# A change to a kernel

A Trainium2 kernel in Tile. Each change is traced through the code before it is run; then its result is given, and at the end why.

## The inputs

From the reference program:

~~~python
D_MODEL = 1024
BATCH = 1
SEQ = 1024
DEPTH = 2
HEAD_DIM = 64
ROT_DIM = HEAD_DIM // 4
ROPE_THETA = 500000.0
A_HEADS = (D_MODEL // 2) // (2 * HEAD_DIM)
B_HEADS = (D_MODEL // 2) // HEAD_DIM
KV_LORA = D_MODEL // 4
IDX_HEADS = 4
IDX_DIM = 64
TOPK_MAX = 256
QBLOCK = 128
C_WIDTH = D_MODEL // 2
CONV_W = 3
POOL_WINDOWS = (2, 4, 8, 16)
POOL_WIDTH = D_MODEL // 2
POOL_GROUP = POOL_WIDTH // len(POOL_WINDOWS)
MEM_LEN = 256
X_HEADS = 4
X_HEAD_DIM = D_MODEL // 8
D_FF = 4 * D_MODEL
EPS = 1e-6
N_EVEN = (DEPTH + 1) // 2
N_ODD = DEPTH // 2
EVEN_SPLITS = (A_HEADS * 2 * HEAD_DIM, A_HEADS * 2 * HEAD_DIM, A_HEADS * 2 * HEAD_DIM,
               B_HEADS * HEAD_DIM, KV_LORA, IDX_HEADS * IDX_DIM, IDX_DIM, IDX_HEADS)
EVEN_IN = sum(EVEN_SPLITS)
ODD_SPLITS = (C_WIDTH, C_WIDTH, C_WIDTH, POOL_WIDTH)
ODD_IN = sum(ODD_SPLITS)
kernel_name = 'hybrid_diff_dsa_conv_pool_trunk'
~~~

The reference program's inputs, by name, type and shape:

~~~text
x: float32 [1, 1024, 1024]
mem: float32 [1, 256, 1024]
positions: int32 [1, 1024]
g_mix: float32 [2, 1024]
g_xattn: float32 [2, 1024]
g_mem: float32 [2, 1024]
g_mlp: float32 [2, 1024]
wq_x: float32 [2, 1024, 512]
wkv_x: float32 [2, 1024, 1024]
gq_x: float32 [2, 128]
gk_x: float32 [2, 128]
wo_x: float32 [2, 512, 1024]
w_up: float32 [2, 1024, 4096]
w_down: float32 [2, 4096, 1024]
w_in_e: float32 [1, 1024, 2628]
gq_a: float32 [1, 64]
gk_a: float32 [1, 64]
lam_q1: float32 [1, 64]
lam_k1: float32 [1, 64]
lam_q2: float32 [1, 64]
lam_k2: float32 [1, 64]
g_sub_a: float32 [1, 128]
g_kv_b: float32 [1, 256]
w_kv_up_b: float32 [1, 256, 1024]
gq_b: float32 [1, 64]
gk_b: float32 [1, 64]
g_kidx: float32 [1, 64]
w_out_e: float32 [1, 1024, 1024]
w_in_o: float32 [1, 1024, 2048]
conv_w: float32 [1, 3, 512]
w_pool: float32 [1, 4, 128, 128]
pool_scale: float32 [1, 512]
w_out_o: float32 [1, 1024, 1024]
~~~

## The kernel

This version passes the check below. Parts that the changes do not touch are left out, as marked.

~~~python
from contextlib import ExitStack
import numpy as np
import concourse.bass as bass
import concourse.tile as tile
from concourse import mybir
from concourse.masks import make_identity
F32 = mybir.dt.float32
F32R = mybir.dt.float32r
BF = mybir.dt.bfloat16
I32 = mybir.dt.int32
AF = mybir.ActivationFunctionType
ALU = mybir.AluOpType
# ... lines 13 to 15 left out
P = 128
D = 1024
S = 1024
NC = D // P
NT = S // P
HW_ = 512
EPS = 1e-6
TOPK = 256
NEG = -1e30
# ... lines 25 to 27 left out
EXT = [max(256, (t + 1) * P) for t in range(NT)]
EOFF = [sum(EXT[:t]) for t in range(NT + 1)]
SOFF = [sum(EXT[2:t]) for t in range(2, NT + 1)]
def drain(gen):
    for _ in gen:
        pass
def weave(side, filler, each=None):
    owed = 0.0
    for want in side:
        owed += want if each is None else each
        while owed > 0:
            v = next(filler, None)
            if v is None:
                break
            owed -= v
def body(tc, x, mem, positions, g_mix, g_xattn, g_mem, g_mlp, wq_x, wkv_x, gq_x, gk_x,
         wo_x, w_up, w_down, w_in_e, gq_a, gk_a, lam_q1, lam_k1, lam_q2, lam_k2,
         g_sub_a, g_kv_b, w_kv_up_b, gq_b, gk_b, g_kidx, w_out_e, w_in_o, conv_w,
# ... lines 46 to 48 left out
    V = nc.vector
    G = nc.gpsimd
    dbg = dbg or {}
    def tap(name, ap):
        if name in dbg:
            nc.gpsimd.dma_start(dbg[name], ap)
    top = ExitStack()
    def pool(name, space=None, st=top, bufs=1, **kw):
        if space is not None:
            kw["space"] = space
        return st.enter_context(tc.tile_pool(name=name, bufs=bufs, **kw))
    cp = pool("const")
    dr = pool("dram", DRAM)
    auxp = pool("aux")
    def aux(name, dt=F32):
        return auxp.tile([P, 1040], dt, name=name, tag="aux", bufs=8)
    nc.scalar.preload_act_table_set("natural_log_exp_and_others")
    ident = cp.tile([P, P], F32, name="ident")
    make_identity(nc, ident)
    ones_d = cp.tile([P, P], F32, name="ones_d")
    G.memset(ones_d, 1.0 / D)
    ones_h = cp.tile([P, P], F32, name="ones_h")
    G.memset(ones_h, 1.0 / P)
    epst = cp.tile([P, 1], F32, name="epst")
    G.memset(epst, EPS)
    grow = cp.tile([P, P], F32, name="grow")
    G.memset(grow, 0.0)
    gat = {}
    row = 0
    for nm, ap in (("g_mix", g_mix), ("g_xattn", g_xattn), ("g_mem", g_mem), ("g_mlp", g_mlp),
                   ("conv_w", conv_w.rearrange("o i c -> (o i) c")), ("pool_scale", pool_scale),
# ... lines 80 to 86 stand in the diff
    def gc(nm, i):
        j = gat[nm] + i
        return gcol[:, j:j + 1]
    def split(src, H, L, scale=None, E=None):
        if scale is None:
            act(H, src, AF.Copy)
            (E or V).tensor_sub(L, src, H.bitcast(F32))
        else:
            act(H, src, AF.Copy, scale=scale)
            V.scalar_tensor_tensor(L, src, scale, H.bitcast(F32), op0=ALU.mult, op1=ALU.subtract)
    def zero(o, like):
        V.tensor_scalar(o, like, BIG, 0.0, op0=ALU.is_gt, op1=ALU.mult)
    def mm3(ps, a, b, first, last):
        (aH, aL), (bH, bL) = a, b
        nc.tensor.matmul(ps, aH, bH, start=first, stop=False)
        nc.tensor.matmul(ps, aH, bL, start=False, stop=False)
        nc.tensor.matmul(ps, aL, bH, start=False, stop=last)
    def newton(o, v, y, t, eps):
        V.scalar_tensor_tensor(t, v, eps, y, op0=ALU.add, op1=ALU.mult)
        V.scalar_tensor_tensor(t, t, -0.5, y, op0=ALU.mult, op1=ALU.mult)
        V.scalar_tensor_tensor(o, t, 1.5, y, op0=ALU.add, op1=ALU.mult)
    def rsqrt(o, ms, y, t, scale=1.0):
        if scale != 1.0:
            V.tensor_scalar(ms, ms, scale, None, op0=ALU.mult)
        act(y, ms, AF.Ln, bias=epst)
        act(y, y, AF.Exp, scale=-0.5)
        newton(o, ms, y, t, EPS)
    xTd = dr.tile([NC, P, S], F32, name="xTd")
    qkvd = dr.tile([S, 8, 3, P], F32, name="qkvd")
    mkvd = dr.tile([2, 2, P, 1024], F32, name="mkvd")
    def mk_w(st, n):
        wp = pool("wp", st=st, reuse_waits="tile")
        def wunit(src, a, b, name, E=None, HL=None):
            raw = wp.tile([P, 1024], F32, name=name + "r", tag="wr", bufs=2)
            nc.sync.dma_start(raw[:, :a * b].rearrange("p (a b) -> p a b", a=a), src)
            if HL is None:
                HL = (wp.tile([P, 1024], F32R, name=name + "h", tag="wh", bufs=n),
                      wp.tile([P, 1024], F32R, name=name + "l", tag="wl", bufs=n))
            H, L = HL
            split(raw[:, :a * b], H[:, :a * b], L[:, :a * b], E=E)
            return (H[:, :a * b].rearrange("p (a b) -> p a b", a=a),
                    L[:, :a * b].rearrange("p (a b) -> p a b", a=a))
        return wunit
    def kcols(w, c0, n):
        return w.rearrange("(c p) n -> p c n", p=P)[:, :, c0:c0 + n]
    att = ExitStack()
    ap_ = pool("att", st=att)
    bias = ap_.tile([P, EOFF[NT]], BF, name="bias")
    fq = ap_.tile([P, NT, 16], F32, name="fq")
# ... lines 136 to 144 stand in the diff
                    channel_multiplier=1)
    G.memset(tri[:, P:], NEG)
    V.tensor_copy(bias[:, 0:256], tri)
    G.memset(bias[:, 256:384], 0.0)
    V.tensor_copy(bias[:, 384:512], tri[:, :P])
    p1 = ExitStack()
    lp = pool("p1", st=p1)
    opp = pool("op1", st=p1)
    psp = pool("ps1", PSUM, st=p1)
    wunit = mk_w(p1, 4)
    def mm(name):
        return psp.tile([P, 512], F32, name=name, tag="mm", bufs=8)
    def op(name):
        return opp.tile([P, HW_], F32R, name=name, tag="op", bufs=32)
    def tmp(name, dt=F32):
# ... lines 160 to 173 stand in the diff
    ssq = sm("ssq", [P, NT])
    r = sm("r", [P, NT])
    r16 = sm("r16", [P, NT])
    ry = sm("ry", [P, NT])
    rt = sm("rt", [P, NT])
    xg = [[None] * NC for _ in range(2)]
    def prep_x(hf):
        for c in range(NC):
            ps = mm("xtp")
            for i in range(4):
                nc.tensor.transpose(ps[:, i * P:(i + 1) * P], xs[4 * hf + i][:, c * P:(c + 1) * P], ident)
            H, L = op("xgH"), op("xgL")
            split(ps, H, L, gc("g_mix", c))
            xg[hf][c] = (H, L)
            xc = tmp("xc")
            if c % 2:
                V.tensor_copy(xc, ps)
# ... lines 191 to 197 stand in the diff
            act(jk, xs[t][:, :D], AF.Square, accum_out=ssq[:, t:t + 1])
# ... lines 199 to 206 stand in the diff
    nc.scalar.dma_start(posi, positions.rearrange("o (t p) -> p (o t)", p=P))
    posf = sm("posf", [P, NT])
    V.tensor_copy(posf, posi)
    ang = lp.tile([P, NT, 8], F32, name="ang", tag="qky", bufs=4)
    for i in range(8):
        V.tensor_scalar(ang[:, :, i], posf, INV[i], None, op0=ALU.mult)
    nn = lp.tile([P, NT, 8], F32, name="nn", tag="qky", bufs=4)
    rr = lp.tile([P, NT, 8], F32, name="rr", tag="qky", bufs=4)
    c1, c2 = 6.25, 17.0 / 512.0
    rest = 2 * np.pi - c1 - c2
    c3 = float(np.round(rest * 2 ** 22) / 2 ** 22)
    c4 = float(np.float32(rest - c3))
    MAGIC = 12582912.0
    V.tensor_scalar(nn, ang, float(1 / (2 * np.pi)), None, op0=ALU.mult)
    V.tensor_scalar(nn, nn, MAGIC, None, op0=ALU.add)
    V.tensor_scalar(nn, nn, MAGIC, None, op0=ALU.subtract)
    for cc, src in ((c1, ang), (c2, rr), (c3, rr), (c4, rr)):
        V.scalar_tensor_tensor(rr, nn, -cc, src, op0=ALU.mult, op1=ALU.add)
    V.tensor_scalar(rr, rr, 0.5, None, op0=ALU.mult)
    r2 = lp.tile([P, NT, 8], F32, name="r2", tag="qky", bufs=4)
    V.tensor_mul(r2, rr, rr)
    def horner(o, cs):
        V.tensor_scalar(o, r2, cs[-1], cs[-2], op0=ALU.mult, op1=ALU.add)
        for cc in cs[-3::-1]:
            V.tensor_mul(o, o, r2)
            V.tensor_scalar(o, o, cc, None, op0=ALU.add)
    fac = [1.0]
    for i in range(1, 16):
        fac.append(fac[-1] * i)
# ... lines 236 to 238 left out
    V.scalar_tensor_tensor(sinT, nn, 2.0, rr, op0=ALU.mult, op1=ALU.mult)
    V.scalar_tensor_tensor(cosT, nn, -2.0, nn, op0=ALU.mult, op1=ALU.mult)
    V.tensor_scalar(cosT, cosT, 1.0, None, op0=ALU.add)
    def grow_bc(ap, n, nm, **kw):
        t_ = lp.tile([P, n], F32, name=nm, **kw)
        nc.scalar.dma_start(t_, ap.to_broadcast([P, n]))
        return t_
    gqa = grow_bc(gq_a, 64, "gqa")
    gka = grow_bc(gk_a, 64, "gka")
    gqb = grow_bc(gq_b, 64, "gqb")
    gkb = grow_bc(gk_b, 64, "gkb")
    gki = grow_bc(g_kidx, 64, "gki")
    l1 = grow_bc(lam_q1, 64, "l1", tag="qky", bufs=4)
    l2 = grow_bc(lam_k1, 64, "l2", tag="qky", bufs=4)
    l3 = grow_bc(lam_q2, 64, "l3", tag="qky", bufs=4)
    l4 = grow_bc(lam_k2, 64, "l4", tag="qky", bufs=4)
    le = sm("le", [P, 2])
    V.tensor_mul(l1, l1, l2)
    V.tensor_mul(l3, l3, l4)
    V.tensor_reduce(le[:, 0:1], l1, axis=AX.X, op=ALU.add)
    V.tensor_reduce(le[:, 1:2], l3, axis=AX.X, op=ALU.add)
# ... lines 260 to 299 stand in the diff
    kiT = aux("kiT", F32R)
    def idx_fin(hf):
        sl = slice(4 * hf, 4 * hf + 4)
        kiv = idxs[:, sl, 256:320]
        ksq = tmp("ksq")[:, :256].rearrange("p (a b) -> p a b", a=4)
        act(ksq, kiv, AF.Square)
        V.tensor_reduce(ki_ms[:, sl], ksq, axis=AX.X, op=ALU.add)
        rsqrt(kf[:, sl], ki_ms[:, sl], ry[:, sl], rt[:, sl], 1.0 / 64)
        V.tensor_mul(kiv, kiv, kf[:, sl, None].to_broadcast([P, 4, 64]))
        V.tensor_mul(kiv, kiv, gki[:, None, :].to_broadcast([P, 4, 64]))
        rope(V, idxs[:, sl, :320].rearrange("p t (h e) -> p t h e", e=64), 4 * hf, 4, 5, "i")
        act(kis[:, sl, :64], kiv, AF.Copy)
        V.tensor_sub(kis[:, sl, 64:], kiv, kis[:, sl, :64].bitcast(F32))
    def kit(hf):
        ps = mm("kitp")
# ... lines 315 to 329 stand in the diff
    NS = NT - 2
    cnt = sm("cnt", [P, NS])
    krow = sm("krow", [P, NS])
    sgn = sm("sgn", [P, NS])
    kext = sm("kext", [P, NS])
    bits = lp.tile([P, NS], I32, name="bits")
    cand = lp.tile([P, NS], I32, name="cand")
    keep = lp.tile([P, NS], I32, name="keep")
    need = sm("need", [P, NS])
    xthr = sm("xthr", [P, NS])
    G.memset(bits, 0)
    for i in range(NS):
        G.memset(kext[:, i:i + 1], float(EXT[i + 2] - TOPK + 1 - TOPK))
    def jnk():
        return lp.tile([P, 1024], BF, name="junk", tag="junk", bufs=1)
    DV = [i for i in range(NS) if i % 2]
    AC = [i for i in range(NS) if i % 2 == 0]
    COL = {i: k for k, i in enumerate(DV + AC)}
    ND = len(DV)
    jact = lp.tile([P, 896], BF, name="jact")
    kact = sm("kact", [P, NS])
    def topk():
        qTs = {}
        def q_prep(t):
            qs = lp.tile([P, 4, 192], F32R, name="qis", tag="qis", bufs=2)
            qv = idxs[:, t, :256].rearrange("p (h e) -> p h e", h=4)
            act(qs[:, :, 0:64], qv, AF.Copy)
            V.tensor_sub(qs[:, :, 64:128], qv, qs[:, :, 0:64].bitcast(F32))
            act(qs[:, :, 128:192], qv, AF.Copy)
            qTs[t] = (qs, aux("qiT", F32R))
        def q_tr(t):
            qs, qT = qTs[t]
            for j in range(2):
                ps = mm("qitp")
# ... lines 364 to 367 left out
                else:
                    act(qT[:, j * 512:(j + 1) * 512], ps, AF.Copy)
        q_prep(2)
        q_prep(3)
        yield 1.
        kit(1)
        q_tr(2)
        yield 1.
        for t in range(2, NT):
            i = t - 2
            qs, qT = qTs[t]
            ext = EXT[t]
            for k0 in range(0, ext, 512):
                kn = min(512, ext - k0)
                m0 = min(k0, ext - 256) if kn < 256 else k0
                mn = max(kn, 256)
                dst = iview(t)[:, k0:k0 + kn]
                for h in range(4):
                    ps = mm("isc")
# ... lines 387 to 389 left out
                    rl = tmp("rl")
                    act(rl[:, :kn], ps[:, k0 - m0:k0 - m0 + kn], AF.Relu)
                    wi = idxs[:, t, 320 + h:321 + h]
                    if h == 0:
                        V.tensor_scalar(dst, rl[:, :kn], wi, None, op0=ALU.mult)
                    else:
                        V.scalar_tensor_tensor(dst, rl[:, :kn], wi, dst, op0=ALU.mult, op1=ALU.add)
                    if h == 1 and k0 == 0:
# ... lines 398 to 401 left out
                    yield 0.6
            dg = iview(t)[:, t * P:(t + 1) * P]
            G.affine_select(dg, dg, pattern=[[-1, P]], compare_op=ALU.is_ge, fill=-BIG / 3, base=0,
                            channel_multiplier=1)
        tap("isc", isc)
        yield 1.
        for i in range(NS):
            c = COL[i]
            V.tensor_scalar(jnk()[:, :EXT[i + 2]], iview(i + 2), 0.0, None, op0=ALU.is_ge, op1=ALU.add,
                            accum_out=cnt[:, c:c + 1])
            G.memset(kext[:, c:c + 1], float(EXT[i + 2] - 2 * TOPK + 1))
            G.memset(kact[:, c:c + 1], float(EXT[i + 2] + 1))
            yield 1.
        V.tensor_scalar(sgn, cnt, float(TOPK), None, op0=ALU.is_lt)
        V.tensor_mul(krow, sgn, kext)
        V.tensor_scalar(krow, krow, float(TOPK), None, op0=ALU.add)
        V.tensor_scalar(sgn, sgn, -2.0, 1.0, op0=ALU.mult, op1=ALU.add)
        V.scalar_tensor_tensor(kact, krow, -2.0, kact, op0=ALU.mult, op1=ALU.add)
        for i in range(NS):
            c = COL[i]
            E = G if i % 2 else V
            E.tensor_scalar(iview(i + 2), iview(i + 2), sgn[:, c:c + 1], 1.0, op0=ALU.mult, op1=ALU.mult)
            yield 0.6
        for b in range(30, -1, -1):
            V.tensor_scalar(cand, bits, 1 << b, None, op0=ALU.bitwise_or)
            cf_ = cand.bitcast(F32)
            for i in AC:
                c = COL[i]
                act(jact[:, :EXT[i + 2]], iview(i + 2), AF.Sign, scale=-1.0, bias=cf_[:, c:c + 1],
                    accum_out=cnt[:, c:c + 1])
            for i in DV:
                c = COL[i]
                V.tensor_scalar(jnk()[:, :EXT[i + 2]], iview(i + 2), cf_[:, c:c + 1], None,
                                op0=ALU.is_ge, op1=ALU.add, accum_out=cnt[:, c:c + 1])
            yield 4.2
            V.tensor_tensor(keep[:, :ND], cnt[:, :ND], krow[:, :ND], op=ALU.is_ge)
            V.tensor_tensor(keep[:, ND:], cnt[:, ND:], kact[:, ND:], op=ALU.is_le)
            V.copy_predicated(bits, keep, cand)
        thr = bits.bitcast(F32)
        for i in AC:
            c = COL[i]
            t = i + 2
            ext = EXT[t]
            far = aux("far")[:, :ext]
            V.tensor_scalar(far, iview(t), thr[:, c:c + 1], BIG, op0=ALU.is_lt, op1=ALU.mult)
            V.tensor_tensor_reduce(far, far, iview(t), op0=ALU.add, op1=ALU.min, scale=1.0, scalar=BIG,
                                   accum_out=xthr[:, c:c + 1])
            yield 1.5
        V.tensor_copy(xthr[:, :ND], thr[:, :ND])
        V.tensor_mul(xthr, xthr, sgn)
        for i in range(NS):
            t = i + 2
            c = COL[i]
            ext = EXT[t]
            v = iview(t)
            E = G if i % 2 else V
            E.tensor_scalar(v, v, sgn[:, c:c + 1], 1.0, op0=ALU.mult, op1=ALU.mult)
            yield 0.6
        for i in range(NS):
            t = i + 2
            c = COL[i]
# ... lines 463 to 480 stand in the diff
        return lambda E: [wunit(kcols(w_in_e[0], c0, 256)[:, 4 * i:4 * i + 4, :], 4, 256, name, E) for i in range(2)]
    def proj(w, name, evac):
        for t in range(NT):
            hf, i = divmod(t, 4)
            sl = slice(i * P, (i + 1) * P)
            ps = mm(name)[:, :256]
            for c in range(NC):
                H, L = xg[hf][c]
                wH, wL = w[c // 4]
                mm3(ps, (H[:, sl], L[:, sl]), (wH[:, c % 4, :], wL[:, c % 4, :]), c == 0, c == NC - 1)
            evac(ps, t)
            yield 2.6
    my = sm("my", [P, NT, 4])
    mt = sm("mt", [P, NT, 4])
    mf = sm("mf", [P, NT, 4])
    def qk_block(mmf, g, j, tabs, h0, scl):
        def run(w):
            ms = lp.tile([P, NT, 4], F32, name="msq", tag="msq", bufs=2)
# ... lines 499 to 508 stand in the diff
                rope(G, y[:, None, :, :], t, 1, 4, "q")
                nc.sync.dma_start(qkvd[t * P:(t + 1) * P, h0 // 2:h0 // 2 + 2, j, :],
                                    y.rearrange("p (a b) e -> p a (b e)", a=2))
# ... lines 512 to 539 stand in the diff
        todo = []
        def ck_tr():
            t, ck = todo.pop(0)
            ps2 = mm("cktp")
            for j in range(2):
                nc.tensor.transpose(ps2[:, j * P:(j + 1) * P], ck[:, j * P:(j + 1) * P], ident)
            for j in range(2):
# ... lines 547 to 569 stand in the diff
            for t in range(NT):
                sl = slice(t * P, (t + 1) * P)
                ps = mm("pkv")[:, :256]
                for j in range(2):
                    mm3(ps, (ckT[j][0][:, sl], ckT[j][1][:, sl]), tuple(z[:, c0:c0 + 256] for z in kvw[j]),
                        j == 0, j == 1)
                evac(ps, t)
                yield 0.65
        return f
    mnat = []
    def mem_load():
        for i in range(2):
            mt_ = aux(f"mem{i}")
            nc.sync.dma_start(mt_[:, :D], mem[0, i * P:(i + 1) * P, :])
            act(jnk(), mt_[:, :D], AF.Square, accum_out=cms[:, i:i + 1])
            mnat.append(mt_)
        rsqrt(cf[:, 0:2], cms[:, 0:2], cy[:, 0:2], ct[:, 0:2], 1.0 / D)
        for i in range(2):
            V.tensor_scalar(mnat[i][:, :D], mnat[i][:, :D], cf[:, i:i + 1], None, op0=ALU.mult)
    mos = [[], []]
    def mem_tr(l):
        mo = mos[l]
        big = [(aux("mH", F32R), aux("mL", F32R)) for _ in range(2)]
        for c in range(0, NC, 2):
            ps = mm("memtp")
            for d_ in range(2):
                for i in range(2):
                    nc.tensor.transpose(ps[:, (2 * d_ + i) * P:(2 * d_ + i + 1) * P],
                                        mnat[i][:, (c + d_) * P:(c + d_ + 1) * P], ident)
            H, L = big[c // 4]
            for d_ in range(2):
                s_ = slice(256 * d_, 256 * d_ + 256)
                o_ = slice(256 * ((c + d_) % 4), 256 * ((c + d_) % 4) + 256)
                split(ps[:, s_], H[:, o_], L[:, o_], gc("g_mem", l * NC + c + d_))
                mo.append((H[:, o_], L[:, o_]))
    def w_mk(l, h):
        return lambda E: wunit(kcols(wkv_x[l], h * P, P), NC, P, "wk", E)
    def w_mv(l, n):
        return lambda E: [wunit(kcols(wkv_x[l], 512 + n * 256, 256)[:, 4 * i:4 * i + 4, :], 4, 256, "wv", E)
                          for i in range(2)]
    mtail = []
# ... lines 611 to 617 stand in the diff
            for c in range(NC):
                mm3(ps, (w[0][:, c, :], w[1][:, c, :]), mo[c], c == 0, c == NC - 1)
            kk = lp.tile([P, 256], F32, name="mkk", tag="qky", bufs=4)
            sq = lp.tile([P, 256], F32, name="mks", tag="qky", bufs=4)
            act(kk, ps, AF.Copy)
            act(sq, ps, AF.Square)
            def tail():
                pm = mm("mkm")[:, :256]
                nc.tensor.matmul(pm, ones_h, sq, start=True, stop=True)
                y = tmp("mky")[:, :256]
                t2 = tmp("mkt")[:, :256]
                rsqrt(sq, pm, y, t2)
                V.scalar_tensor_tensor(kk, kk, gc("gk_x", l), sq, op0=ALU.mult, op1=ALU.mult)
                nc.sync.dma_start(mkvd[l, 0, :, h * 256:(h + 1) * 256], kk)
            while mtail:
                mtail.pop(0)()
            mtail.append(tail)
            yield 2.6
        return run
    def mv_block(l, n):
        def run(w):
            while mtail:
                mtail.pop(0)()
            if n == 1 and l == 0:
                mem_tr(1)
            mo = mos[l]
            for i in range(2):
                ps = mm("mv")[:, :256]
                for c in range(NC):
                    H, L = mo[c]
                    sl = slice(i * P, (i + 1) * P)
                    mm3(ps, (H[:, sl], L[:, sl]), (w[c // 4][0][:, c % 4, :], w[c // 4][1][:, c % 4, :]),
                        c == 0, c == NC - 1)
                vv = tmp("mvv")[:, :256]
                act(vv, ps, AF.Copy)
                nc.sync.dma_start(mkvd[l, 1, :, i * 512 + n * 256:i * 512 + (n + 1) * 256], vv)
                yield 2.6
        return run
    QT = [(fq, 0.125), (nfq, -0.125)]
# ... lines 657 to 697 stand in the diff
    p2 = ExitStack()
    up = pool("p2", st=p2, reuse_waits="tile")
    psp2 = pool("ps2", PSUM, st=p2, reuse_waits="tile")
    def pm2(name):
        return psp2.tile([P, 512], F32, name=name, tag="mm", bufs=4)
# ... lines 703 to 708 stand in the diff
    pairs_ = iter([(u, pr) for u in range(8) for pr in range(4)])
    def load():
        u, pr = next(pairs_, (None, None))
        if u is not None:
            tk = up.tile([P, 2, 3, P], F32, name="tok", tag="tok", bufs=3)
            nc.sync.dma_start(tk.rearrange("p t j e -> p t (j e)"),
                              qkvd[pr * 256:(pr + 1) * 256, u].rearrange("(t p) j e -> p t (j e)", p=P))
            toks.append(tk)
    load()
    load()
    def prep(u):
        U = units[u] = {}
        U["kq"] = [up.tile([P, 2, S], F32R, name=nm, tag=nm, bufs=2) for nm in ("kqH", "kqL")]
        U["v"] = up.tile([P, NT, 2, P], F32R, name="v", tag="v", bufs=2)
        vH, vL = [U["v"][:, :, i, :] if u < 4 else U["v"][:, :, :, 64 * i:64 * i + 64] for i in range(2)]
        for pr in range(4):
            tk = toks.pop(0)
            load()
            kv = tk[:, :, 1, :].rearrange("p t (h e) -> p t h e", h=2)
            G.tensor_mul(kv, kv, fk[:, 2 * pr:2 * pr + 2, 2 * u:2 * u + 2][:, :, :, None].to_broadcast([P, 2, 2, 64]))
            vv = tk[:, :, 2, :] if u < 4 else tk[:, :, 2, :].rearrange("p t (h e) -> p t h e", h=2)
            ts_ = slice(2 * pr, 2 * pr + 2)
            act(vH[:, ts_], vv, AF.Copy)
            G.tensor_sub(vL[:, ts_], vv, vH[:, ts_].bitcast(F32))
            yield
# ... lines 734 to 738 left out
            yield
    steps = [(u, t) for u in range(8) for t in (range(NT) if u < 7 else (6, 7, 4, 5, 2, 3, 0, 1))]
    st_ = {}
    def scores(i):
        u, t = steps[i]
        ext = EXT[t]
        T = st_[i] = dict(p=[])
        for nm in ("mx", "nb", "su"):
            T[nm] = up.tile([P, 2], F32, name=nm, tag=nm, bufs=4)
        kq = units[u]["kq"]
        T["p"] = [up.tile([P, 1024], F32, name="p", tag="p", bufs=9) for c in range(2)]
        mx2 = up.tile([P, 2], F32, name="mx2", tag="mx2", bufs=2) if ext > 512 else None
        for k0 in range(0, ext, 512):
            kn = min(512, ext - k0)
            ps = psp2.tile([P, 2, 512], F32, name="lg", tag="lg", bufs=2)
            for n, (a, b) in enumerate(((0, 0), (0, 1), (1, 0))):
                for c in range(2):
                    cs = slice(64 * c, 64 * c + 64)
                    nc.tensor.matmul(ps[:, c, :kn], kq[a][cs, 1, t * P:t * P + P], kq[b][cs, 0, k0:k0 + kn],
                                     start=n == 0, stop=n == 2)
            m0 = EOFF[t] + k0 if u >= 4 else S - t * P + k0
            mask = (bias if u >= 4 else caus)[:, m0:m0 + kn]
            for c in range(2):
                V.tensor_tensor_reduce(T["p"][c][:, k0:k0 + kn], ps[:, c, :kn], mask, op0=ALU.add, op1=ALU.max,
                                       scale=1.0, scalar=-3e38, accum_out=(mx2 if k0 else T["mx"])[:, c:c + 1])
# ... lines 764 to 766 left out
    def exps(i):
        u, t = steps[i]
        T, ext = st_[i], EXT[t]
        for c in range(2):
            hd = 2 * u + c
            act(T["p"][c][:, :ext], T["p"][c][:, :ext], AF.Exp, bias=T["nb"][:, c:c + 1], scale=fq[:, t, hd:hd + 1],
                accum_out=T["su"][:, c:c + 1])
    def norms(i):
        u, t = steps[i]
        T, ext = st_[i], EXT[t]
        ri = T["su"]
        p0, p1_ = T["p"]
        if u < 4:
            dg = DG.setdefault((u, t // 2), None) if t % 2 else up.tile([P, 2, P], F32, name="dg", tag="dg", bufs=3)
# ... lines 781 to 783 left out
            G.tensor_scalar(dg[:, t % 2, :], ident, ri[:, 0:1], ri[:, 0:1], op0=ALU.mult, op1=ALU.mult)
# ... lines 785 to 793 left out
    def combine(i):
        u, t = steps[i]
        T, ext = st_[i], EXT[t]
# ... lines 797 to 815 left out
        ps = pm2("ptp")
# ... lines 817 to 821 left out
    def values(i):
# ... lines 823 to 847 left out
        if isA:
            scr = up.tile([P, 3, 256], F32, name="scr", tag="scr", bufs=2)
            sq, y, t2 = scr[:, 0, :], scr[:, 1, :], scr[:, 2, :]
# ... lines 851 to 866 left out
    drain(prep(0))
# ... lines 868 to 883 left out
        for h, k0 in gs[:nh_]:
# ... lines 885 to 889 left out
        for h, k0 in gs[nh_:]:
# ... lines 891 to 900 left out
    wunit = mk_w(top, 4)
# ... lines 902 to 905 left out
    def mm(name):
        return psp3.tile([P, 512], F32, name=name, tag="mm", bufs=8)
    def op(name):
        return opp3.tile([P, HW_], F32R, name=name, tag="op", bufs=32)
    def tmp(name, dt=F32):
        return lp3.tile([P, 512], dt, name=name, tag="tmp", bufs=6)
# ... lines 912 to 915 left out
    class Stage:
# ... lines 917 to 921 left out
        def chunk(self, hf, c):
            src = xT[c][:, hs[hf]]
            H, L = op("xgH"), op("xgL")
# ... lines 925 to 929 left out
            else:
                sq = tmp("sq")
# ... lines 932 to 967 left out
    def mix_split(hf, c):
        H, L = op("mxH"), op("mxL")
# ... lines 970 to 980 left out
    for c, _ in enumerate(wout(0)):
        mix_split(1, c)
        x_load(1, c)
    drain(wout(1))
    for c in range(NC):
        tap(f"xa{c}", xT[c])
    def cross(l, s, nxt):
        ph = ExitStack()
        xp_ = pool(f"cross{l}", st=ph)
        scale = float(P) ** -0.5
# ... lines 991 to 997 left out
        def queries():
# ... lines 999 to 1008 left out
            for hf in range(2):
                for h in range(4):
# ... lines 1011 to 1014 left out
                    HL = aux("qHL", F32R)
                    q = tmp("q")
                    V.tensor_mul(q, ps, rb)
                    sq = tmp("qsq")
# ... lines 1019 to 1026 left out
        def soft(hf):
            prs = {}
            PT = {}
            def A(t):
# ... lines 1031 to 1034 left out
                for hp in range(2):
                    ps = mm("xlg")
                    for i in range(2):
                        h = 2 * hp + i
                        H, L = qn[hf][h]
# ... lines 1040 to 1046 left out
                for hp in range(2):
                    pr = op("xp").bitcast(F32)
                    for i in range(2):
                        h = 2 * hp + i
                        act(pr[:, i * 256:(i + 1) * 256], lgs[hp][:, i * 256:(i + 1) * 256], AF.Exp,
                            bias=mx[:, h:h + 1], scale=scale, accum_out=su[:, h:h + 1])
                    prs[t].append(pr)
                V.reciprocal(su, su)
                for hp in range(2):
                    pv = prs[t][hp].rearrange("p (h k) -> p h k", h=2)
# ... lines 1057 to 1097 left out
        for _ in range(5):
            next(Q)
        weave(soft(0), Q)
        drain(Q)
# ... lines 1102 to 1104 left out
        drain(W)
        ph.close()
        drain(wo(1))
    def pairs(ngroup, first, nxt, last=None):
# ... lines 1109 to 1124 left out
    def mlp(l, s, nxt):
        def first(g):
            w = [wunit(kcols(w_up[l], g * 256 + i * P, P), NC, P, "wu") for i in range(2)]
            ops = [[None, None], [None, None]]
            for hf in range(2):
                for i in range(2):
# ... lines 1131 to 1136 left out
                    HL = aux("uHL", F32R)
# ... lines 1138 to 1151 left out
    G.iota(rec, pattern=[[1, 16]], base=1, channel_multiplier=0, allow_small_or_imprecise_dtypes=True)
# ... lines 1153 to 1158 left out
        for hf in range(2):
# ... lines 1160 to 1163 left out
    def conv_chunk(j):
# ... lines 1165 to 1169 left out
        def e2(hf, ps):
            sl = u[:, 16 + hf * 512:528 + hf * 512]
# ... lines 1172 to 1177 left out
        def e3(hf, ps):
# ... lines 1179 to 1186 left out
            HL = aux("cHL", F32R)
# ... lines 1188 to 1191 left out
    def pool_chunk(g):
# ... lines 1193 to 1202 left out
        for st in range(g + 1):
            sh = 1 << st
# ... lines 1205 to 1216 left out
        for hf in range(2):
            HL = aux("pHL", F32R)
# ... lines 1219 to 1247 left out
        ps = mm("fin")
# ... lines 1249 to 1260 left out
def kernel(**inputs):
# ... lines 1262 to 1265 left out
    for name in _INS:
        a = np.ascontiguousarray(inputs[name])
        arrays[f"in_{name}_dram"] = a
        args.append(nc.dram_tensor(f"in_{name}_dram", a.shape, mybir.dt.from_np(a.dtype), kind="ExternalInput").ap())
    args.append(nc.dram_tensor("out_0_dram", (1, S, D), F32, kind="ExternalOutput").ap())
# ... lines 1271 to 1274 left out
~~~

## The check

Each version is built for the chip and then run in the instruction-level simulator with its race detector on. The run must end, and the outputs must be finite and agree with the reference within bounds. A version can fail by a data race, a semaphore race, a deadlock, NaN or inf, wrong values, a read of memory that it has not written, or a refusal by the build. The simulator fills memory that was never written with NaN and refuses most reads of bytes that still belong to an earlier tile. Tile gives a tile its slot at its first write; tiles of one tag take their slots in the order in which the code first writes them, while other ready work may be reordered; a deadlock over slots is found when the kernel is built. The race detector takes semaphore waits and drains, with what follows from them, as order. Queue order serves between TensorE's matmuls and transposes, except in the row-tile case below; on another engine it does not order a compute instruction's write after an earlier compute instruction's read, whatever the distance. It also counts as data races, when nothing orders them, two engines on one PSUM bank and 32-partition quadrant, reads included; two matmuls from different row tiles of one tiling mode into one bank and quadrant; and two Pool instructions in which different Q7 cores both read or both write the same 16 partitions, the cores being counted from each operand's start partition. A wait on an engine's compute instruction covers its earlier compute instructions. Most reads of SBUF or PSUM bytes last written under another tensor's name are refused, padding included.

## Change 1, to the kernel above

~~~diff
--- before.py
+++ after.py
@@ -80,7 +80,7 @@
                    ("gq_x", gq_x), ("gk_x", gk_x), ("g_kv_b", g_kv_b), ("g_sub_a", g_sub_a)):
         v = ap.rearrange("l (c p) -> (l c) p", p=P)
         n = v.shape[0]
-        nc.gpsimd.dma_start(grow[row:row + n, :], v)
+        (nc.gpsimd if len(gat) % 2 else nc.scalar).dma_start(grow[row:row + n, :], v)
         gat[nm] = row
         row += n
     gcol = cp.tile([P, P], F32, name="gcol")
@@ -136,9 +136,6 @@
     nfq = ap_.tile([P, NT, 16], F32, name="nfq")
     fk = ap_.tile([P, NT, 16], F32, name="fk")
     lam = ap_.tile([P, 1], F32, name="lam")
-    gsub = ap_.tile([P, 1], F32, name="gsub")
-    eps_1 = ap_.tile([P, P], F32, name="eps_1")
-    G.memset(eps_1, EPS)
     tri = ap_.tile([P, 256], BF, name="tri")
     G.memset(tri, 0.0)
     G.affine_select(tri[:, :P], tri[:, :P], pattern=[[-1, P]], compare_op=ALU.is_ge, fill=NEG, base=0,
@@ -160,14 +157,19 @@
         return lp.tile([P, 512], dt, name=name, tag="tmp", bufs=4)
     def sm(name, shape):
         return lp.tile(shape, F32, name=name, tag=name)
-    xs = []
-    for t in range(NT):
-        xt = aux(f"x{t}")
-        nc.sync.dma_start(xt[:, :D], x[0, t * P:(t + 1) * P, :])
-        xs.append(xt)
-        if t == 3:
-            widx = [wunit(kcols(w_in_e[0], 2304, 324)[:, k0:k1, :], k1 - k0, 324, "wi", V)
-                    for k0, k1 in ((0, 3), (3, 6), (6, 8))]
+    xs = [aux(f"x{t}") for t in range(NT)]
+    def x_in(t, a, b):
+        nc.sync.dma_start(xs[t][:, a:b], x[0, t * P:(t + 1) * P, a:b])
+    widx = []
+    def widx_in(k0, k1):
+        widx.append(wunit(kcols(w_in_e[0], 2304, 324)[:, k0:k1, :], k1 - k0, 324, "wi", V))
+    for t in range(4):
+        x_in(t, 0, HW_)
+    widx_in(0, 3)
+    for t in range(4):
+        x_in(t, HW_, D)
+    widx_in(3, 6)
+    widx_in(6, 8)
     pg = mm("pg")
     nc.tensor.transpose(pg[:, :P], grow, ident)
     V.tensor_copy(gcol, pg[:, :P])
@@ -191,7 +193,7 @@
             else:
                 act(xc, ps, AF.Copy)
             nc.sync.dma_start(xTd[c, :, hf * HW_:(hf + 1) * HW_], xc)
-            yield 0.5
+            yield 0.9
     def stat_x(hf):
         for t in range(4 * hf, 4 * hf + 4):
             jk = lp.tile([P, 1024], BF, name="junk", tag="junk", bufs=1)
@@ -199,8 +201,42 @@
         sl = slice(4 * hf, 4 * hf + 4)
         rsqrt(r[:, sl], ssq[:, sl], ry[:, sl], rt[:, sl], 1.0 / D)
         V.tensor_scalar(r16[:, sl], r[:, sl], 1.0 / 16.0, None, op0=ALU.mult)
-    drain(prep_x(0))
-    stat_x(0)
+    idxs = lp.tile([P, NT, 324], F32, name="idxs")
+    def idx_proj(hf, prep):
+        ps = [mm("pidx") for _ in range(4)]
+        for c in range(NC):
+            next(prep)
+            H, L = xg[hf][c]
+            wH, wL = widx[c // 3]
+            for i in range(4):
+                sl = slice(i * P, (i + 1) * P)
+                mm3(ps[i][:, :324], (H[:, sl], L[:, sl]), (wH[:, c % 3, :], wL[:, c % 3, :]), c == 0, c == NC - 1)
+            yield 2.5
+        stat_x(hf)
+        for i in range(4):
+            t = 4 * hf + i
+            act(idxs[:, t, :320], ps[i][:, :320], AF.Copy, scale=r[:, t:t + 1])
+            act(idxs[:, t, 320:324], ps[i][:, 320:324], AF.Copy, scale=r16[:, t:t + 1])
+    drain(idx_proj(0, prep_x(0)))
+    for t in range(4, NT):
+        x_in(t, 0, D)
+    def rope(E, v, t0, nt, nh, tag):
+        co = cosT[:, t0:t0 + nt, None, :].to_broadcast([P, nt, nh, 8])
+        si = sinT[:, t0:t0 + nt, None, :].to_broadcast([P, nt, nh, 8])
+        a, b = v[:, :, :, 0:8], v[:, :, :, 8:16]
+        sh = [P, nt, nh, 8]
+        n = nt * nh * 8
+        if n > 64:
+            ts_ = [tmp("rp")[:, :n] for i in range(4)]
+        else:
+            ts_ = [lp.tile([P, n], F32, name=f"rp{i}", tag=f"rp{i}", bufs=2) for i in range(4)]
+        ts_ = [z.rearrange("p (a b c) -> p a b c", a=nt, b=nh) for z in ts_]
+        E.tensor_mul(ts_[0], a, co)
+        E.tensor_mul(ts_[1], b, si)
+        E.tensor_mul(ts_[2], b, co)
+        E.tensor_mul(ts_[3], a, si)
+        E.tensor_sub(a, ts_[0], ts_[1])
+        E.tensor_add(b, ts_[2], ts_[3])
     cosT = lp.tile([P, NT, 8], F32, name="cosT")
     sinT = lp.tile([P, NT, 8], F32, name="sinT")
     posi = lp.tile([P, NT], I32, name="posi")
@@ -260,40 +296,6 @@
     act(le, le, AF.Exp)
     V.tensor_sub(lam, le[:, 0:1], le[:, 1:2])
     V.tensor_scalar(lam, lam, LAM_INIT, -1.0, op0=ALU.add, op1=ALU.mult)
-    def rope(E, v, t0, nt, nh, tag):
-        co = cosT[:, t0:t0 + nt, None, :].to_broadcast([P, nt, nh, 8])
-        si = sinT[:, t0:t0 + nt, None, :].to_broadcast([P, nt, nh, 8])
-        a, b = v[:, :, :, 0:8], v[:, :, :, 8:16]
-        sh = [P, nt, nh, 8]
-        n = nt * nh * 8
-        if n > 64:
-            ts_ = [tmp("rp")[:, :n] for i in range(4)]
-        else:
-            ts_ = [lp.tile([P, n], F32, name=f"rp{i}", tag=f"rp{i}", bufs=2) for i in range(4)]
-        ts_ = [z.rearrange("p (a b c) -> p a b c", a=nt, b=nh) for z in ts_]
-        E.tensor_mul(ts_[0], a, co)
-        E.tensor_mul(ts_[1], b, si)
-        E.tensor_mul(ts_[2], b, co)
-        E.tensor_mul(ts_[3], a, si)
-        E.tensor_sub(a, ts_[0], ts_[1])
-        E.tensor_add(b, ts_[2], ts_[3])
-    idxs = lp.tile([P, NT, 324], F32, name="idxs")
-    def idx_proj(ts_):
-        for t in ts_:
-            ps = mm("pidx")
-            hf, i = divmod(t, 4)
-            sl = slice(i * P, (i + 1) * P)
-            for c in range(NC):
-                H, L = xg[hf][c]
-                wH, wL = widx[c // 3]
-                mm3(ps[:, :324], (H[:, sl], L[:, sl]), (wH[:, c % 3, :], wL[:, c % 3, :]), c == 0, c == NC - 1)
-            act(idxs[:, t, :320], ps[:, :320], AF.Copy, scale=r[:, t:t + 1])
-            act(idxs[:, t, 320:324], ps[:, 320:324], AF.Copy, scale=r16[:, t:t + 1])
-            yield 3.3
-    px = prep_x(1)
-    next(px)
-    weave(px, idx_proj(range(4)), 1.65)
-    stat_x(1)
     ki_ms = sm("kms", [P, NT])
     kf = sm("kf", [P, NT])
     kis = aux("kis", F32R)[:, :1024].rearrange("p (t e) -> p t e", t=NT)
@@ -315,15 +317,7 @@
         for i in range(4):
             nc.tensor.transpose(ps[:, i * P:(i + 1) * P], kis[:, 4 * hf + i, :].bitcast(F32), ident)
         V.tensor_copy(kiT[:, hf * 512:(hf + 1) * 512], ps)
-    ip = idx_proj(range(4, 8))
-    next(ip)
     idx_fin(0)
-    next(ip)
-    next(ip)
-    kit(0)
-    next(ip)
-    idx_fin(1)
-    tap("idxs", idxs)
     isc = lp.tile([P, SOFF[-1]], F32, name="isc")
     def iview(t):
         return isc[:, SOFF[t - 2]:SOFF[t - 2] + EXT[t]]
@@ -463,18 +457,17 @@
             ext = EXT[t]
             v = iview(t)
             th = xthr[:, c:c + 1]
-            gt = aux("gt")[:, :ext]
             eq = aux("eq")[:, :ext]
             cu = aux("cu")[:, :ext]
-            V.tensor_scalar(gt, v, th, None, op0=ALU.is_gt, op1=ALU.add, accum_out=cnt[:, c:c + 1])
+            V.tensor_scalar(jnk()[:, :ext], v, th, None, op0=ALU.is_gt, op1=ALU.add, accum_out=cnt[:, c:c + 1])
             V.tensor_scalar(eq, v, th, None, op0=ALU.is_equal)
             V.tensor_tensor_scan(cu, eq, eq, 0.0, op0=ALU.add, op1=ALU.bypass)
             yield 1.5
             V.tensor_scalar(need[:, c:c + 1], cnt[:, c:c + 1], -1.0, float(TOPK), op0=ALU.mult, op1=ALU.add)
             V.scalar_tensor_tensor(eq, cu, need[:, c:c + 1], eq, op0=ALU.is_le, op1=ALU.mult)
-            V.scalar_tensor_tensor(gt, gt, -1.0, eq, op0=ALU.add, op1=ALU.add)
+            V.scalar_tensor_tensor(eq, v, th, eq, op0=ALU.is_gt, op1=ALU.add)
             yield 1.5
-            act(bias[:, EOFF[t]:EOFF[t] + ext], gt, AF.Copy, scale=-NEG)
+            G.tensor_scalar(bias[:, EOFF[t]:EOFF[t] + ext], eq, -1.0, -NEG, op0=ALU.add, op1=ALU.mult)
             yield 0.5
         tap("bias", bias)
     def w_in(c0, name):
@@ -499,10 +492,7 @@
             def evac(ps, t):
                 pv = ps.rearrange("p (h e) -> p h e", h=4)
                 sq = lp.tile([P, 4, 64], F32, name="sq", tag="sq", bufs=2)
-                if scl:
-                    act(sq, pv, AF.Square, scale=r[:, t:t + 1])
-                else:
-                    act(sq, pv, AF.Square)
+                act(sq, pv, AF.Square, scale=scl[:, t:t + 1])
                 y = lp.tile([P, 4, 64], F32, name="qky", tag="qky", bufs=4)
                 V.tensor_mul(y, pv, g[:, None, :].to_broadcast([P, 4, 64]))
                 V.tensor_reduce(ms[:, t, :], sq, axis=AX.X, op=ALU.add)
@@ -512,28 +502,22 @@
             yield from mmf(w, evac)
             rsqrt(mf, ms, my, mt, 1.0 / 64)
             for tab, k in tabs:
-                if scl:
-                    V.scalar_tensor_tensor(tab[:, :, h0:h0 + 4], mf, k, r[:, :, None].to_broadcast([P, NT, 4]),
-                                           op0=ALU.mult, op1=ALU.mult)
-                else:
-                    V.tensor_scalar(tab[:, :, h0:h0 + 4], mf, k, None, op0=ALU.mult)
+                V.scalar_tensor_tensor(tab[:, :, h0:h0 + 4], mf, k, scl[:, :, None].to_broadcast([P, NT, 4]),
+                                       op0=ALU.mult, op1=ALU.mult)
         return run
     def v_block(mmf, u0, scl):
         def run(w):
             def evac(ps, t):
                 y = lp.tile([P, 256], F32, name="vy", tag="qky", bufs=4)
-                if scl:
-                    act(y, ps, AF.Copy, scale=r[:, t:t + 1])
-                else:
-                    act(y, ps, AF.Copy)
+                act(y, ps, AF.Copy, scale=scl[:, t:t + 1])
                 nc.sync.dma_start(qkvd[t * P:(t + 1) * P, u0:u0 + 2, 2, :],
                                     y.rearrange("p (a b) -> p a b", a=2))
             yield from mmf(w, evac)
         return run
     cms = sm("cms", [P, NT])
     cf = sm("cf", [P, NT])
-    cy = sm("cy", [P, NT])
-    ct = sm("ct", [P, NT])
+    cy, ct = ry, rt
+    ckr = sm("ckr", [P, NT])
     ckT = []
     def ck_block(w):
         ckT.extend([(aux(f"ckH{i}", F32R), aux(f"ckL{i}", F32R)) for i in range(2)])
@@ -547,23 +531,23 @@
                 split(ps2[:, j * P:(j + 1) * P], ckT[j][0][:, t * P:(t + 1) * P],
                       ckT[j][1][:, t * P:(t + 1) * P], gc("g_kv_b", j))
         def evac(ps, t):
-            ck = lp.tile([P, 256], F32, name="ck", tag="ck", bufs=2)
-            act(ck, ps, AF.Copy, scale=r[:, t:t + 1])
+            ck = lp.tile([P, 256], F32, name="ck", tag="ck", bufs=3)
+            act(ck, ps, AF.Copy)
             jk = lp.tile([P, 256], F32, name="ckj", tag="sq", bufs=2)
-            act(jk, ck, AF.Square, accum_out=cms[:, t:t + 1])
-            sl = slice(t, t + 1)
-            rsqrt(cf[:, sl], cms[:, sl], cy[:, sl], ct[:, sl], 1.0 / 256)
-            V.tensor_scalar(ck, ck, cf[:, sl], None, op0=ALU.mult)
+            act(jk, ps, AF.Square, scale=r[:, t:t + 1], accum_out=cms[:, t:t + 1])
             todo.append((t, ck))
-            if t:
+            if len(todo) > 2:
                 ck_tr()
         yield from proj(w, "pck", evac)
-        ck_tr()
+        while todo:
+            ck_tr()
+        rsqrt(cf, cms, cy, ct, 1.0 / 256)
+        V.tensor_mul(ckr, cf, r)
     kvw = []
     def kv_load():
         for j in range(2):
             H, L = aux("kvH", F32R), aux("kvL", F32R)
-            wunit(w_kv_up_b[0, j * P:(j + 1) * P, :].rearrange("p (a n) -> p a n", a=1), 1, D, "kv", V, (H, L))
+            wunit(w_kv_up_b[0, j * P:(j + 1) * P, :].rearrange("p (a n) -> p a n", a=1), 1, D, "kv", G, (H, L))
             kvw.append((H, L))
     def kvproj(c0):
         def f(_, evac):
@@ -611,7 +595,6 @@
     def mk_block(l, h):
         def run(w):
             if h == 0 and l == 0:
-                mem_load()
                 mem_tr(0)
             mo = mos[l]
             ps = mm("mk")[:, :256]
@@ -657,41 +640,73 @@
     KT = [(fk, 1.0)]
     def pj(name):
         return lambda w, ev: proj(w, name, ev)
-    qa = [(w_in(u * 256, "qa"), qk_block(pj("pqa"), gqa, 0, QT, 4 * u, True)) for u in range(2)]
-    ka = [(w_in(512 + u * 256, "ka"), qk_block(pj("pka"), gka, 1, KT, 4 * u, True)) for u in range(2)]
-    va = [(w_in(1024 + u * 256, "va"), v_block(pj("pva"), 2 * u, True)) for u in range(2)]
-    qb = [(w_in(1536 + u * 256, "qb"), qk_block(pj("pqb"), gqb, 0, QT, 8 + 4 * u, True)) for u in range(2)]
+    va = [(w_in(1024 + u * 256, "va"), v_block(pj("pva"), 2 * u, r)) for u in range(2)]
+    qa = [(w_in(u * 256, "qa"), qk_block(pj("pqa"), gqa, 0, QT, 4 * u, r)) for u in range(2)]
+    ka = [(w_in(512 + u * 256, "ka"), qk_block(pj("pka"), gka, 1, KT, 4 * u, r)) for u in range(2)]
+    qb = [(w_in(1536 + u * 256, "qb"), qk_block(pj("pqb"), gqb, 0, QT, 8 + 4 * u, r)) for u in range(2)]
     ck = [(w_in(2048, "ck"), ck_block)]
     kvs = []
     for u in range(2):
-        kvs += [qk_block(kvproj(u * 256), gkb, 1, KT, 8 + 4 * u, False),
-                v_block(kvproj(512 + u * 256), 4 + 2 * u, False)]
+        kvs += [qk_block(kvproj(u * 256), gkb, 1, KT, 8 + 4 * u, ckr),
+                v_block(kvproj(512 + u * 256), 4 + 2 * u, ckr)]
     mems = []
     for l in range(2):
-        mems += [(w_mk(l, h), mk_block(l, h)) for h in range(4)]
-        mems += [(w_mv(l, n), mv_block(l, n)) for n in range(2)]
-    early = va + mems + ck + qa
-    late = ka + qb
+        mems += [(w_mk(l, h), mk_block(l, h), 1) for h in range(4)]
+        mems += [(w_mv(l, n), mv_block(l, n), 2) for n in range(2)]
     def all_blocks():
-        blocks = early + late
-        w = blocks[0][0](G)
-        for n, (_, run) in enumerate(blocks):
-            nw = blocks[n + 1][0](G if n + 1 < len(early) else V) if n + 1 < len(blocks) else None
-            yield from run(w)
-            if n == len(early) - 1:
-                yield None
-            w = nw
+        blocks = va + qa + ka + ck + qb
+        order, first, uses = [], [], {}
+        mi = iter(range(len(mems)))
+        for b in range(len(blocks)):
+            first.append(("b", b))
+            for t in range(NT):
+                order.append(("b", b))
+                if 1 <= b < 5 and t in (1, 3, 6):
+                    m = next(mi)
+                    first.append(("m", m))
+                    order += [("m", m)] * (mems[m][2])
+        size = {k: 2 if k[0] == "b" else mems[k[1]][2] for k in first}
+        left = {k: order.count(k) for k in first}
+        room = 4
+        w, gens = {}, {}
+        def ask():
+            nonlocal room
+            while first and size[first[0]] <= room:
+                k = first.pop(0)
+                room -= size[k]
+                w[k] = (blocks if k[0] == "b" else mems)[k[1]][0](G)
+        ask()
+        for k in order:
+            if k not in gens:
+                gens[k] = (blocks if k[0] == "b" else mems)[k[1]][1](w[k])
+            v = next(gens[k])
+            left[k] -= 1
+            if not left[k]:
+                drain(gens[k])
+                room += size[k]
+                ask()
+            if k == ("b", 5) and left[k] == 4:
+                kv_load()
+            if k[0] == "b" and k[1] >= 7:
+                weave(iter((v,)), kv, 1.4)
+            yield v
     def all_kv():
         for run in kvs:
             yield from run(None)
+    kv = all_kv()
     ab = all_blocks()
-    first = iter(lambda: next(ab), None)
-    weave(topk(), first)
-    drain(first)
-    kv_load()
-    weave((0.65 for _ in ab), all_kv())
-    while mtail:
-        mtail.pop(0)()
+    px = prep_x(1)
+    ip = idx_proj(1, px)
+    for _ in range(4):
+        next(ab)
+    mem_load()
+    drain(ip)
+    kit(0)
+    idx_fin(1)
+    tap("idxs", idxs)
+    weave(topk(), ab)
+    drain(ab)
+    drain(kv)
     tap("fq", fq)
     tap("fk", fk)
     p1.close()
@@ -703,6 +718,9 @@
     caus = up.tile([P, S + 2 * P], BF, name="caus")
     G.memset(caus[:, :S], 0.0)
     V.tensor_copy(caus[:, S:], tri)
+    gsub = up.tile([P, 1], F32, name="gsub")
+    eps_1 = up.tile([P, P], F32, name="eps_1")
+    G.memset(eps_1, EPS)
     units = {}
     mix = []
     toks = []
~~~

### Trace

1. Hunks in order.
- `grow` loads alternate between the gpsimd and scalar queues.
- `gsub`, `eps_1` leave pool `att`; the last hunk puts them in `p2`.
- `xs` are declared first, loaded in column halves for t 0 to 3; `widx_in` makes three `wunit` tiles (tags `wr` bufs 2, `wh`/`wl` bufs 4).
- `prep_x` yields 0.9.
- `idx_proj(hf, prep)` holds four `pidx` tiles (PSUM tag `mm`, bufs 8) over all c and steps `prep_x` inside; `rope` moves up.
- The old idx driving code goes.
- `topk` tail: `gt` replaced by `junk` and `eq`; the bias is written by GpSimd.
- `scl` becomes an AP (`r` or `ckr`); the ck norm is deferred, `ck` bufs 3, `cy, ct = ry, rt`.
- `kv_load` splits on G; `mem_load` leaves `mk_block`.
- `all_blocks` is rewritten with a weight budget `room = 4`; the driver runs four `next(ab)` before `drain(ip)`.

2. `grow` loads. The rows are disjoint, `G.memset(grow, 0.0)` precedes, and Tile orders each DMA after the memset and before the transpose into `pg`. Both queues may issue plain copies. Closed.

3. x loads. For t 0 to 3, columns 0:512 and 512:1024 are both written before `prep_x(0)` reads them; t 4 to 7 are loaded after `idx_proj(0)` and read only by `prep_x(1)` and `stat_x(1)`. Eight `aux` slots serve eight `xs`. Closed.

4. `idx_proj(0, prep_x(0))`. Eight trips call `next(prep)` eight times, and `prep_x` yields eight times. Live `mm` tiles: four `pidx`, one `xtp` at a time plus lookahead, and `pg` early. Are eight banks enough? Four remain for `xtp`, each freed once its split and copy finish. Groups sit in separate banks, so no `first_mm` clears a neighbour's bits. Closed for hf = 0.

5. What is live when the driver starts? `widx` is read by `idx_proj` through `wH, wL = widx[c // 3]`, for hf 0 and again for hf 1. `ip = idx_proj(1, px)` only builds a generator; nothing of it has been traced when `for _ in range(4): next(ab)` runs. So all three `widx` tiles keep their `wh`/`wl` slots: three of four.

6. The first `next(ab)` calls `ask()` with `room = 4`: block b0 has size 2, so room is 2; b1 has size 2, so room is 0. Each block is `[wunit(...) for i in range(2)]`. First writes of tag `wh`, in code order:
- widx[0], widx[1], widx[2]: slots 0 to 2;
- b0 half 0: slot 3;
- b0 half 1: no free slot, as `wunit = mk_w(p1, 4)` gives four;
- b1 halves 0 and 1: behind it.
`room` does not count `widx`. So b0 half 1 waits for a `widx` tile to be released. The earliest is widx[0], after its last reads: trips c = 0, 1, 2 of `idx_proj(1)`, in code after the four steps.

7. Is that a mere delay? Ready work may pass a stalled instruction, so trips c = 0 to 2 could run ahead, provided they find PSUM slots. The four steps are `proj` of b0 (`va`) at t = 0 to 3. Each does `ps = mm(name)[:, :256]` and, for c = 0 to 7, `wH, wL = w[c // 4]`. Trips c = 0 to 3 use half 0, which is in slot 3, so `pva` 0 to 3 get their first writes. Trip c = 4 needs half 1, which has no slot. `evac(ps, t)` reads only after c = 7, so no `pva` bank is freed. Four of eight `mm` slots are held.

8. Now `drain(ip)`, by hand, in order of `mm` first writes:
- c = 0: `next(prep)` writes `xtp` 0 into the fifth slot; its split and copy finish, and the slot frees.
- `pidx` 0 to 3 take the four slots left. Each is released only by the two `act(idxs...)` reads that follow the loop over all eight c.
- Held: four `pva` and four `pidx`, eight of eight.
- c = 1: `next(prep)` does `ps = mm("xtp")`, whose first write is a transpose. No slot is free.
Without `xtp` 1 there is no `xg[1][1]`, so trip c = 1 of `idx_proj(1)` cannot run, nor c = 2.

9. Could an ordering escape? Tiles of one tag are first written in code order, so `pva` 0 to 3 come before `xtp` 0 and `pidx` 0 to 3, and these before `xtp` 1. Taking `pidx` 3 later does not help, because `xtp` 1 stands behind it. The eight banks cannot grow: `[P, 512]` F32 is 2 KiB, one bank, and the Trainium skill gives eight banks per partition. Earlier holders (`pg`, the hf 0 `pidx` and `xtp`) are all read and gone. `mem_load` writes no `mm` tile.

The cycle: `pva` waits for b0 half 1; that waits for widx[0]; that waits for trips c = 1 and 2 of `idx_proj(1)`; these wait for `xtp` 1; that waits for a bank held by `pva` or by `pidx`; and `pidx` waits for trips up to c = 7. In the old driver the `idx_proj` runs finished before `all_blocks` started, which released `widx` first. The wait is therefore circular.

10. Remaining places, briefly. `aux` later: kvw (4) and ckT (4) fill all eight slots while `far` is wanted in `topk`; kv and ab use no later `aux` tile and need nothing from `far`, so that is only a delay. `mem_tr(1)` beside the mos[0] tiles is likewise relieved by the `mv` matmuls, whose operands are ready.

11. Values. In `ck`, Square with scale `r` gives the mean square of r·ps, and `ckr = cf·r` restores the factor later; the kv evacuations read `ckr`, so Tile orders them after it. The last combine, (v>th)+eq, then (−1)·(1e30), gives 0 or −1e30, as before. The GpSimd operands are all SBUF: `eq` and `bias` are not PSUM, and `G` in `wunit` subtracts SBUF tiles. Closed.

12. `gsub` and `eps_1` now belong to `p2`; the lines that write and read `gsub` are left out, so nothing is decided there. Space moves by about 1 KiB for the third `ck` and drops elsewhere; the total cannot be formed.

13. Weighing. The circular wait of steps 6 to 9 rests on printed buffer counts and loops, and holds on every schedule, because first-write order per tag is fixed. It is met when slots are allocated at build, before any value is computed. The forecast is a deadlock over the `mm` and `wh`/`wl` slots.

Verdict before the run: it deadlocks (chance of passing: 5 in 100).

### Result

The version deadlocked.

~~~text
DeadlockException: Deadlock detected!
Tile vah_527 (needed by I-529, InstActivation from kernel.py::92) is waiting for a slot of tag 'wh' of pool 'wp' (bufs=4); all of that tag's slots are held by vah_521, wih_134, wih_144, wih_150.
Tile var_537 (needed by I-538, InstDMACopy from kernel.py::121) is waiting for a slot of tag 'wr' of pool 'wp' (bufs=2); all of that tag's slots are held by var_525, var_531.
Tile xtp_699 (needed by I-700, InstMatmult from kernel.py::186) is waiting for a slot of tag 'mm' of pool 'ps1' (bufs=8); all of that tag's slots are held by pidx_671, pidx_672, pidx_673, pidx_674, pva_543, pva_571, pva_599, pva_627.
If the tiles on a line above must be live at the same time, raise bufs= for their tag or give some of them another tag.
  line 1289, in kernel: with tile.TileContext(nc, schedule_with_timeline_sim=True) as tc:
~~~

## Trying a fix

Steps 5 to 9 found this circular wait. Tile vah_527 needs a 'wh' slot of wih_134, wih_144 or wih_150, while xtp_699 finds all eight 'mm' banks held by pidx_671 to pidx_674 and four pva tiles. widx[0] must have its last reads before the pva steps.

~~~diff
--- before.py
+++ after.py
@@ -698,4 +698,6 @@
     px = prep_x(1)
     ip = idx_proj(1, px)
+    for _ in range(3):
+        next(ip)
     for _ in range(4):
         next(ab)
~~~

Trips c = 0 to 2 hold four pidx banks and one passing xtp, then free widx[0] for the second half of block 0. Each pva is then evacuated, with four banks beside pidx. The halves of block 1 wait for widx[1] and widx[2], whose readers need no further weights. No buffer grows. The risk is a second fault in the later weave, where aux fills with kvw and ckT; by count that is only a delay. Chance of passing: 80 in 100.

The patched version passed the check.

The pass confirms that the build orders every slot wait and that outputs, races and reads check out; it was not run on a chip. The patch cures the fault. It gives up tracing the block steps ahead of the first three `idx_proj(1)` trips. "`widx[0]` must have its last reads before the pva steps" is too strong: with two `pva` tiles, two banks remain for `xtp`. `room = 4` still does not count `widx`.

## Why change 1 failed

The trace had the cycle right. The rule that decides it is that tiles of one tag are first written in code order, and that a slot is free only after its tile's last use; the order comes from the stated Tile rule. A generator that is built but not started contributes no reads and no first writes, so the first writes traced before it stand ahead of its own first writes of the same tag in that order.

Before the change, every trip of both `idx_proj` runs stood in the code before the first step of `all_blocks`, so the weights of the blocks waited only for readers already traced.

On a chip. The build stops while the instructions are being ordered, so no program exists and nothing reaches a chip.

The trace in hindsight. Steps 5 to 9 decided it. Counting tiles and instructions from `pidx_674` (12 for the first `prep_x` trip, then 12 matmuls) makes `xtp_699` the transpose of c = 1, as step 8 said.

Step 11 is false in "gives the mean square": `accum_out` receives a sum over 256 elements, and the `1.0 / 256` in the later `rsqrt` makes it a mean; its conclusion stands.

The doubts of steps 2, 3, 4, 10, 11 and 12 concern lines that the patched version keeps, and it passed, so the result settles them for this check. Step 12 left `gsub` to left-out lines. No second fault was named.

To carry over. When a driver starts one generator of blocks before another has been traced, list the tiles the unstarted one must still read, add them to the slots of each shared tag, and check that a budget such as `room` counts them. Do the same for PSUM tiles held across a whole loop that also needs new tiles of that tag.
